# A change to a kernel

A Trainium2 kernel in Tile. Each change is traced through the code before it is run; then its result is given, and at the end why.

## The inputs

From the reference program:

~~~python
D_MODEL = 1024
BATCH = 1
SEQ = 2048
DEPTH = 1
D_INNER = 2 * D_MODEL
M_WIDTH = D_INNER // 2
M_HEADS = 4
M_DV = M_WIDTH // M_HEADS
M_DQK = M_DV // 2
M_QK = M_HEADS * M_DQK
M_CHUNK = 128
GATE_CAP = 15.0
S_WIDTH = D_INNER - M_WIDTH
S_HEADDIM = 64
S_HEADS = S_WIDTH // S_HEADDIM
S_GROUPS = 2
S_STATE = 128
S_CONV = 4
S_CHUNK = 128
S_CONV_CH = S_WIDTH + 2 * S_GROUPS * S_STATE
EPS = 1e-6
IN_SIZES = (M_QK, M_QK, M_WIDTH, M_HEADS, M_HEADS, M_WIDTH, M_WIDTH, S_WIDTH, S_CONV_CH, S_HEADS)
D_IN_PROJ = sum(IN_SIZES)
SPLIT_POINTS = tuple(int(p) for p in np.cumsum(IN_SIZES)[:-1])
kernel_name = "hymba_mlstm_ssd_parallel_heads"
_first_inputs = setup_inputs
~~~

The reference program's inputs, by name, type and shape:

~~~text
x: float32 [1, 2048, 1024]
norm_w: float32 [1, 1024]
w_in: float32 [1, 1024, 6680]
b_igate: float32 [1, 4]
b_fgate: float32 [1, 4]
conv_w: float32 [1, 1536, 4]
conv_b: float32 [1, 1536]
dt_bias: float32 [1, 16]
a_log: float32 [1, 16]
d_skip: float32 [1, 16]
mlstm_norm_w: float32 [1, 1024]
ssd_norm_w: float32 [1, 1024]
w_out: float32 [1, 2048, 1024]
final_norm_w: float32 [1024]
~~~

## The kernel

This version passes the check below.

~~~python
import math
from contextlib import ExitStack
import concourse.bass as bass
import concourse.tile as tile
from concourse import mybir
from concourse._compat import with_exitstack
from concourse.masks import make_identity
F32 = mybir.dt.float32
F32R = mybir.dt.float32r
BF16 = mybir.dt.bfloat16
AF = mybir.ActivationFunctionType
ALU = mybir.AluOpType
PSUM = bass.MemoryType.PSUM
DRAM = bass.MemoryType.DRAM
P = 128
DM = 1024
KT = DM // P
SEQ = 2048
TB = 512
NTB = SEQ // TB
NCH = TB // P
NBLK = SEQ // P
SUP = 2 * TB
NSUP = SEQ // SUP
MH = 4
DV = 256
SH = 16
SG = 2
HPG = SH // SG
HD = 64
GW = HPG * HD
CAP = 15.0
EPS = 1e-6
OFF_Q, OFF_K, OFF_V, OFF_I, OFF_O, OFF_ZM, OFF_ZS, OFF_X, OFF_DT = (
    0, 512, 1024, 2048, 2056, 3080, 4104, 5128, 6664)
OFF_B = OFF_X + 1024
OFF_C = OFF_B + 256
NG = 24
NEG = -1.0e30
NV = DV + 2
QS = float(P) ** -0.5
LOG1P = [2.0 / (2 * i + 1) for i in range(8)]
PHASES = ["h0", "g0", "h1", "h2", "h3", "g1"]
RNAMES = ["R11", "R21", "T2", "T3", "T1", "R22", "T4"]
USE = ["L11", "L12", "S2", "S3", "S1", "S4", "L22"]
def bc(ap, n):
    return ap.unsqueeze(len(ap.shape)).broadcast_to(list(ap.shape) + [n])
def pair_cols(ph):
    n = int(ph[1])
    if ph[0] == "h":
        return [("raw", 0, OFF_Q + n * P, OFF_K + n * P),
                ("raw", 2, OFF_V + n * DV, OFF_V + n * DV + P),
                ("oz", 0, OFF_O + n * DV, OFF_ZM + n * DV),
                ("oz", 1, OFF_O + n * DV + P, OFF_ZM + n * DV + P)]
    return [("conv", 2, OFF_X + n * GW, OFF_X + n * GW + P),
            ("conv", 4, OFF_X + n * GW + 2 * P, OFF_X + n * GW + 3 * P),
            ("conv", 0, OFF_B + n * P, OFF_C + n * P),
            ("zs", 6, OFF_ZS + n * GW, OFF_ZS + n * GW + P),
            ("zs", 8, OFF_ZS + n * GW + 2 * P, OFF_ZS + n * GW + 3 * P)]
@with_exitstack
def hybrid_layer(ctx, tc, x, norm_w, w_in, b_igate, b_fgate, conv_w, conv_b, dt_bias,
                 a_log, d_skip, mlstm_norm_w, ssd_norm_w, w_out, final_norm_w, out):
    nc = tc.nc
    ctx.enter_context(tc.manual_schedule(engines={mybir.EngineType.PE}))
    x, out = x[0], out[0]
    w_in, w_out = w_in[0], w_out[0]
    dram = ctx.enter_context(tc.tile_pool(name="dram", bufs=1, space=DRAM))
    cst = ctx.enter_context(tc.tile_pool(name="cst", bufs=1))
    psp = ctx.enter_context(tc.tile_pool(name="psp", bufs=4, space=PSUM))
    psr = ctx.enter_context(tc.tile_pool(name="psr", bufs=4, space=PSUM))
    sml = ctx.enter_context(tc.tile_pool(name="sml", bufs=1))
    main = ctx.enter_context(tc.tile_pool(name="main", bufs=1))
    def pj_tile():
        return psp.tile([P, TB], F32, tag="pj", name="pj")
    def rc_tile():
        return psr.tile([P, TB], F32, tag="rc", name="rc")
    def mk(shape, tag, bufs, nm, dt=F32):
        small = shape[-1] < 128 and len(shape) < 4 and math.prod(shape[1:]) < 100
        return (sml if small else main).tile(shape, dt, tag=tag, name=nm, bufs=bufs)
    def ot(nm, n=1024):
        return mk([P, SUP + 16], "o", 4, nm)[:, 0:n]
    def wt_(nm):
        return mk([P, 1024], "w", 3, nm)
    def tt_(nm):
        return mk([P, 1024], "t", 1, nm)
    def r2(nm, n=512):
        return mk([P, n], "r2", 6, nm)
    def r1(nm, n=NV):
        return mk([P, 272], "r1", 8, nm)[:, 0:n]
    def r5(nm, n=P):
        return mk([P, n], "r5", 8, nm)
    ident = cst.tile([P, P], F32, name="ident")
    make_identity(nc, ident)
    ones = cst.tile([P, P], F32, name="ones")
    nc.vector.memset(ones, 1.0)
    tri = cst.tile([P, P], F32, name="tri")
    nc.gpsimd.affine_select(out=tri, in_=ones, pattern=[[1, P]], compare_op=ALU.is_ge,
                            fill=0.0, base=0, channel_multiplier=-1)
    maskneg = cst.tile([P, P], F32, name="maskneg")
    nc.vector.tensor_scalar(maskneg, tri, -NEG, NEG, op0=ALU.mult, op1=ALU.add)
    mhalf = cst.tile([P, 1], F32, name="mhalf")
    nc.vector.memset(mhalf, -0.5)
    lns = cst.tile([P, 16], F32, name="lns")[:, 0:1]
    nc.vector.memset(lns, math.log(QS))
    gbias = cst.tile([P, NG], F32, name="gbias")
    abc = cst.tile([P, SH], F32, name="abc")
    dcol = cst.tile([P, SG, HPG // 2], F32, name="dcol")
    cw = cst.tile([P, 12, 4], F32, name="cw")
    cb = cst.tile([P, 12], F32, name="cb")
    nwo = cst.tile([P, 16], F32, name="nwo")
    nwc = cst.tile([P, KT], F32, name="nwc")
    halo = cst.tile([P, 12, 3], F32, name="halo")
    nc.vector.memset(halo, 0.0)
    mcar = cst.tile([MH, 1], F32, name="mcar")
    nc.vector.memset(mcar, 0.0)
    def load_consts():
        nc.sync.dma_start(gbias[:, 0:4], b_igate[0].partition_broadcast(P))
        nc.sync.dma_start(gbias[:, 4:8], b_fgate[0].partition_broadcast(P))
        nc.sync.dma_start(gbias[:, 8:24], dt_bias[0].partition_broadcast(P))
        nc.sync.dma_start(abc, a_log[0].partition_broadcast(P))
        nc.scalar.activation(abc, abc, AF.Exp)
        nc.vector.tensor_scalar_mul(abc, abc, -1.0)
        for i in range(2):
            nc.sync.dma_start(dcol[i * HD:(i + 1) * HD],
                              d_skip[0].rearrange("(g r i) -> i g r", g=SG, i=2)[i].partition_broadcast(HD))
        nc.sync.dma_start(cw, conv_w[0].rearrange("(t p) k -> p t k", p=P))
        nc.sync.dma_start(cb, conv_b[0].rearrange("(t p) -> p t", p=P))
        nc.sync.dma_start(nwo[:, 0:8], mlstm_norm_w[0].rearrange("(t p) -> p t", p=P))
        nc.sync.dma_start(nwo[:, 8:16], ssd_norm_w[0].rearrange("(t p) -> p t", p=P))
        nc.sync.dma_start(nwc, norm_w[0].rearrange("(t p) -> p t", p=P))
        nc.vector.tensor_scalar_mul(cw, cw, 0.5)
        nc.vector.tensor_scalar_mul(cb, cb, 0.5)
        nc.vector.tensor_scalar_mul(nwo[:, 0:8], nwo[:, 0:8], 0.25 * float(DV) ** 0.5)
        nc.vector.tensor_scalar_mul(nwo[:, 8:16], nwo[:, 8:16], 0.5)
    hd = [[dram.tile([P, 6, SUP], F32, name=f"hd{s}_{h}") for h in range(MH)] for s in range(NSUP)]
    gd = [[dram.tile([P, 10, SUP], F32, name=f"gd{s}_{g}") for g in range(SG)] for s in range(NSUP)]
    mixd = [[dram.tile([P, 8, P], F32, name=f"mix{j}_{c}") for c in range(NBLK)] for j in range(2)]
    mrowd = [dram.tile([2, MH, TB], F32, name=f"mrow{b}") for b in range(NTB)]
    arowd = [dram.tile([NCH, SH, P], F32, name=f"arow{b}") for b in range(NTB)]
    sumd = {}
    ymd = [dram.tile([P, DM], F32, name=f"ym{c}") for c in range(NBLK)]
    S = {}
    clock = [0]
    due = []
    hsd = {o: dram.tile([P, 2, 4, TB], F32, name="hs" + o) for o in RNAMES}
    cd = [dram.tile([P, NV], F32, name=f"cd{h}") for h in range(MH)]
    hdd = [dram.tile([P, GW], F32, name=f"hdd{g}") for g in range(SG)]
    wsd = [{o: dram.tile([P, 2, 4, TB], F32, name=f"ws{j}{o}") for o in RNAMES} for j in range(2)]
    S = {}
    clock = [0]
    due = []
    def later(n, fn):
        due.append((clock[0] + n, fn))
    def tick(n=1):
        clock[0] += n
        for t, fn in list(due):
            if t <= clock[0]:
                due.remove((t, fn))
                fn()
    def split(ops, o, src):
        hi, lo = (mk([P, 4, P], "lr", 10, o + k, F32R) for k in "hl")
        v = src.rearrange("p (k c) -> p k c", k=4)
        nc.scalar.copy(hi, v)
        nc.vector.tensor_sub(lo, v, hi.bitcast(F32))
        ops[o] = (hi, lo)
    def left_sums(ops, a, b, save=None):
        lo, up = slice(0, 512), slice(512, 1024)
        split(ops, "L11", a[:, lo])
        yield
        split(ops, "L12", a[:, up])
        yield
        s = mk([P, 1024], "ws", 1, "ls")
        nc.vector.tensor_add(s[:, lo], b[:, lo], b[:, up])
        nc.vector.tensor_sub(s[:, up], s[:, lo], a[:, lo])
        split(ops, "S2", s[:, up])
        yield
        nc.vector.tensor_sub(a[:, lo], a[:, lo], b[:, lo])
        split(ops, "S3", a[:, lo])
        yield
        split(ops, "S1", s[:, lo])
        if save is not None:
            nc.sync.dma_start(save[:, 0, :], s)
        yield
        nc.vector.tensor_sub(a[:, up], a[:, up], s[:, up])
        split(ops, "S4", a[:, up])
        if save is not None:
            nc.sync.dma_start(save[:, 1, :], a)
        yield
        split(ops, "L22", b[:, up])
        yield
    def left_w(ops, s, ca, cb_):
        def wcols(c, r0=0):
            return w_in[r0:, c:c + P].rearrange("(k p) c -> p k c", p=P)
        lo, up = slice(0, 512), slice(512, 1024)
        a = wt_("wa")
        nc.sync.dma_start(a.rearrange("p (k c) -> p k c", k=8), wcols(ca))
        if s == 0:
            b = wt_("wb")
            nc.sync.dma_start(b.rearrange("p (k c) -> p k c", k=8), wcols(cb_))
            yield
            d = sumd[ca] = dram.tile([P, 2, 1024], F32, name=f"sum{ca}")
            yield from left_sums(ops, a, b, d)
            return
        s12 = wt_("s12")
        nc.sync.dma_start(s12, sumd[ca][:, 0, :])
        yield
        split(ops, "L11", a[:, lo])
        yield
        s34 = mk([P, 1024], "ws", 1, "s34")
        nc.sync.dma_start(s34, sumd[ca][:, 1, :])
        split(ops, "L12", a[:, up])
        yield
        split(ops, "S2", s12[:, up])
        yield
        split(ops, "S3", s34[:, lo])
        l22 = r2("l22")
        nc.sync.dma_start(l22.rearrange("p (k c) -> p k c", k=4), wcols(cb_, 512))
        yield
        split(ops, "S1", s12[:, lo])
        yield
        split(ops, "S4", s34[:, up])
        yield
        split(ops, "L22", l22)
        yield
    def left_mix(ops, j, c):
        t = [wt_("mx0"), wt_("mx1")]
        for i in range(2):
            nc.sync.dma_start(t[i].rearrange("p (k c) -> p k c", k=8), mixd[j][c + i])
        yield
        yield from left_sums(ops, *t)
    def product(ps, L, R, start):
        lh, ll = L
        rh, rl = R
        for k in range(4):
            for n, (l, r) in enumerate(((lh, rh), (lh, rl), (ll, rh))):
                nc.tensor.matmul(ps, lhsT=l[:, k, :], rhs=r[:, k, :], start=start and k + n == 0,
                                 stop=k == 3 and n == 2, skip_group_check=True)
    def strassen(L, R, oa, ob, copy):
        pa = pj_tile()
        product(pa, L["L11"], R["R11"], True)
        nc.scalar.copy(oa[0], pa)
        yield
        ps = pj_tile()
        product(ps, L["L12"], R["R21"], True)
        nc.vector.tensor_add(oa[0], ps, oa[0])
        yield
        product(pa, L["S2"], R["T2"], False)
        nc.scalar.copy(ob[0], pa)
        yield
        pd = pj_tile()
        product(pd, L["S3"], R["T3"], True)
        yield
        product(pa, L["S1"], R["T1"], False)
        nc.scalar.copy(ob[1], pa)
        nc.vector.tensor_add(ob[1], pd, ob[1])
        yield
        product(pa, L["S4"], R["R22"], False)
        copy(oa[1], pa)
        yield
        product(pd, L["L22"], R["T4"], False)
        nc.vector.tensor_add(ob[0], pd, ob[0])
    def halves(t, o=0):
        return t[:, o:o + TB], t[:, o + TB:o + SUP]
    def evac_copy(dst, ps):
        nc.scalar.copy(dst, ps)
    def pair(L, R, s, ph, kind, j):
        n = int(ph[1])
        if kind == "conv":
            a, b = ot("ca", SUP + 3), ot("cbt", SUP + 3)
            yield from strassen(L, R, halves(a, 3), halves(b, 3), evac_copy)
            for i, raw in enumerate((a, b)):
                t = (8 + 2 * i + n) if j == 0 else n * 4 + j - 2 + i
                nc.scalar.copy(raw[:, 0:3], halo[:, t, :])
                nc.scalar.copy(halo[:, t, :], raw[:, SUP:SUP + 3])
                dst = tt_("cd")
                nc.scalar.activation(dst, raw[:, 0:SUP], AF.Identity, scale=cw[:, t, 0:1],
                                     bias=cb[:, t:t + 1])
                for q in range(1, 4):
                    nc.vector.scalar_tensor_tensor(dst, raw[:, q:q + SUP], cw[:, t, q:q + 1], dst,
                                                   op0=ALU.mult, op1=ALU.add)
                nc.scalar.activation(raw[:, 0:SUP], dst, AF.Tanh)
                nc.vector.scalar_tensor_tensor(raw[:, 0:SUP], raw[:, 0:SUP], 1.0, dst, op0=ALU.add, op1=ALU.mult)
                nc.sync.dma_start(gd[s][n][:, j + i, :], raw[:, 0:SUP])
            yield
            return
        a, b = ot("oa"), ot("ob")
        if kind == "oz":
            def first(dst, ps):
                nc.scalar.activation(dst, ps, AF.Tanh, scale=0.5)
            yield from strassen(L, R, halves(a), halves(b), first)
            nc.scalar.activation(a[:, 0:TB], a[:, 0:TB], AF.Tanh, scale=0.5)
            t = tt_("tz")
            nc.scalar.activation(t, b, AF.Tanh, scale=0.5)
            nc.vector.scalar_tensor_tensor(b, a, 1.0, b, op0=ALU.add, op1=ALU.mult)
            nc.vector.scalar_tensor_tensor(b, t, 1.0, b, op0=ALU.add, op1=ALU.mult)
            nc.sync.dma_start(hd[s][n][:, 4 + j, :], b)
        elif kind == "raw":
            yield from strassen(L, R, halves(a), halves(b), evac_copy)
            nc.sync.dma_start(hd[s][n][:, j, :], a)
            nc.sync.dma_start(hd[s][n][:, j + 1, :], b)
        else:
            yield from strassen(L, R, halves(a), halves(b), evac_copy)
            for i, z in enumerate((a, b)):
                t = tt_("tz")
                nc.scalar.activation(t, z, AF.Tanh, scale=0.5)
                nc.vector.scalar_tensor_tensor(z, t, 1.0, z, op0=ALU.add, op1=ALU.mult)
                nc.sync.dma_start(gd[s][n][:, j + i, :], z)
        yield
    def out_pair(L, R, j, c):
        a, b = ot("oa"), ot("ob")
        gen = strassen(L, R, halves(a), halves(b), evac_copy)
        for _ in range(4):
            yield next(gen)
        xr = []
        for i in range(2):
            ct = c + i
            src = x[ct * P:(ct + 1) * P, :] if j == 0 else ymd[ct]
            if i == 0:
                t = tt_("xr")
                nc.sync.dma_start(t, src)
                xr.append((t[:, 0:TB], t[:, TB:]))
            else:
                t = [mk([P, 512], "hq", 3, "xr") for _ in range(2)]
                for k in range(2):
                    nc.sync.dma_start(t[k], src[:, k * TB:(k + 1) * TB])
                xr.append(t)
        yield from gen
        for i, t in enumerate((a, b)):
            ct = c + i
            for k in range(2):
                h = t[:, k * TB:(k + 1) * TB]
                (nc.vector if j and i else nc.gpsimd).tensor_add(h, h, xr[i][k])
            if j == 0:
                nc.sync.dma_start(ymd[ct], t)
                continue
            sq = mk([P, 1], "fsq", 2, "fsq")
            nc.scalar.activation(mk([P, DM], "r2", 6, "fj", BF16), t, AF.Square, accum_out=sq)
            nc.gpsimd.tensor_scalar(sq, sq, 1.0 / DM, EPS, op0=ALU.mult, op1=ALU.add)
            nc.gpsimd.tensor_tensor(sq, sq, mhalf, op=ALU.pow)
            nc.vector.scalar_tensor_tensor(t, t, sq, S["fw"], op0=ALU.mult, op1=ALU.mult)
            nc.sync.dma_start(out[ct * P:(ct + 1) * P, :], t)
        yield
    def right_tile(o):
        return tuple(mk([P, 4, TB], o + k, 1, o + k, F32R) for k in "hl")
    def refill(o, d):
        rt = right_tile(o)
        for i in range(2):
            nc.sync.dma_start(rt[i].bitcast(F32), d[o][:, i])
        return rt
    def halves_out(src, dst):
        hi, lo = (mk([P, 512], "hq", 3, "hq" + k, F32R) for k in "hl")
        nc.scalar.copy(hi, src)
        dst(0, hi.bitcast(F32))
        nc.vector.tensor_sub(lo, src, hi.bitcast(F32))
        dst(1, lo.bitcast(F32))
    def tok_norm(r0, nwb, t):
        if r0 is not None:
            nc.sync.dma_start(t, x[r0:r0 + P, :])
        ss = mk([P, 1], "ss", 4, "ss")
        jk = mk([P, DM], "r2", 6, "jk", BF16)
        nc.scalar.activation(jk, t, AF.Square, accum_out=ss)
        nc.gpsimd.tensor_scalar(ss, ss, 1.0 / DM, EPS, op0=ALU.mult, op1=ALU.add)
        nc.gpsimd.tensor_tensor(ss, ss, mhalf, op=ALU.pow)
        if nwb is not None:
            nc.vector.scalar_tensor_tensor(t, t, ss, nwb, op0=ALU.mult, op1=ALU.mult)
        else:
            nc.scalar.activation(t, t, AF.Copy, scale=ss)
    def tok_turn(t):
        q = []
        for kh in range(2):
            ps = rc_tile()
            for k in range(4):
                nc.tensor.transpose(ps[:, k * P:(k + 1) * P], t[:, (kh * 4 + k) * P:(kh * 4 + k + 1) * P], ident)
            q.append(ps)
        return q
    def start_h():
        R = {o: right_tile(o) for o in RNAMES}
        xs = [ot("xs") for _ in range(NCH)]
        xt = [tt_("xt") if c % 2 == 0 else mk([P, HPG, P], "e4", 1, "xt").rearrange("p a b -> p (a b)")
              for c in range(2)]
        nwb = wt_("nwb")
        for c in range(NCH):
            nc.sync.dma_start(xs[c], x[c * P:(c + 1) * P, :])
            if c == 0:
                nc.sync.dma_start(nwb, norm_w[0].partition_broadcast(P))
        yield R
        for c in range(2):
            nc.sync.dma_start(xt[c], x[TB + c * P:TB + (c + 1) * P, :])
        def put(o, c, src):
            hi, lo = (t[:, :, c * P:(c + 1) * P] for t in R[o])
            v = src.rearrange("p (k c) -> p k c", k=4)
            nc.scalar.copy(hi, v)
            nc.vector.tensor_sub(lo, v, hi.bitcast(F32))
        for c in range(NCH):
            tok_norm(None, nwb, xs[c])
            q = tok_turn(xs[c])
            put("R11", c, q[0])
            put("R21", c, q[1])
        for c in range(NCH):
            if c >= 2:
                xt.append(tt_("xt") if c % 2 == 0 else mk([P, HPG, P], "e4", 1, "xt").rearrange("p a b -> p (a b)"))
                nc.sync.dma_start(xt[c], x[TB + c * P:TB + (c + 1) * P, :])
            tok_norm(None, nwb, xt[c])
            q2 = tok_turn(xt[c])
            q1 = tok_turn(xs[c])
            t12, t1, t2 = r2("t12"), r2("t1"), r2("t2")
            nc.scalar.copy(t12, q2[0])
            nc.vector.tensor_sub(t1, t12, q1[0])
            nc.vector.tensor_sub(t2, q2[1], t1)
            put("T2", c, t2)
            nc.vector.tensor_sub(t12, q2[1], t12)
            put("T3", c, t12)
            put("T1", c, t1)
            put("R22", c, q2[1])
            nc.vector.tensor_sub(t2, q1[1], t2)
            put("T4", c, t2)
            yield R
    def sums_out(q, dst):
        def put(o, t):
            halves_out(t, lambda i, v: dst(o, i, v))
        put("R11", q[0, 0])
        yield
        nc.vector.tensor_sub(q[0, 0], q[0, 1], q[0, 0])
        put("T1", q[0, 0])
        yield
        nc.vector.tensor_sub(q[0, 1], q[1, 1], q[0, 1])
        put("T3", q[0, 1])
        yield
        nc.vector.tensor_sub(q[0, 0], q[1, 1], q[0, 0])
        put("T2", q[0, 0])
        yield
        put("R22", q[1, 1])
        yield
        put("R21", q[1, 0])
        yield
        nc.vector.tensor_sub(q[1, 0], q[1, 0], q[0, 0])
        put("T4", q[1, 0])
        yield
    def next_h():
        for c in range(NCH):
            d = slice(c * P, (c + 1) * P)
            e = mk([P, HPG, P], "e4", 1, "qe").rearrange("p a b -> p (a b)")
            q = {(0, 0): e[:, 0:TB], (1, 0): e[:, TB:]}
            for i in range(2):
                if i:
                    for kh in range(2):
                        q[kh, 1] = mk([P, 6, P], "g3", 2, "qg").rearrange("p a b -> p (a b)")[:, 0:TB]
                xt = tt_("xt")
                tok_norm(SUP + i * TB + c * P, None, xt)
                for _ in range(6):
                    yield
                ps = tok_turn(xt)
                for kh in range(2):
                    for k in range(4):
                        m = slice(k * P, (k + 1) * P)
                        nc.scalar.activation(q[kh, i][:, m], ps[kh][:, m], AF.Copy,
                                             scale=nwc[:, kh * 4 + k:kh * 4 + k + 1])
            yield
            def dst(o, i, v):
                nc.sync.dma_start(hsd[o][:, i, :, d], v.rearrange("p (k c) -> p k c", k=4))
            yield from sums_out(q, dst)
    def next_w():
        for j in range(2):
            for k in range(4):
                e = mk([P, HPG, P], "e4", 1, "we").rearrange("p a b -> p (a b)")
                q = {(0, 0): e[:, 0:TB], (1, 0): e[:, TB:]}
                for b in range(2):
                    q[b, 1] = mk([P, 6, P], "g3", 2, "wg").rearrange("p a b -> p (a b)")[:, 0:TB]
                for a in range(2):
                    r = j * 8 + a * 4 + k
                    for b in range(2):
                        u = q[a, b]
                        nc.sync.dma_start(u, w_out[r * P:(r + 1) * P, b * TB:(b + 1) * TB])
                for _ in range(3):
                    yield
                for a in range(2):
                    r = j * 8 + a * 4 + k
                    for b in range(2):
                        nc.scalar.activation(q[a, b], q[a, b], AF.Copy, scale=nwo[:, r:r + 1])
                def dst(o, i, v):
                    nc.sync.dma_start(wsd[j][o][:, i, k, :], v)
                yield from sums_out(q, dst)
    def gates_mm(s, R):
        wg = mk([P, 512], "hq", 3, "wg")[:, 0:16 * NG] if s else r2("wg", 4 * 4 * NG)
        wv = wg.rearrange("p (o k c) -> p o k c", o=4, k=4)
        for o in range(2):
            for c0, w, o0 in ((OFF_I, 8, 0), (OFF_DT, SH, 8)):
                nc.sync.dma_start(wv[:, o, :, o0:o0 + w],
                                  w_in[o * 512:(o + 1) * 512, c0:c0 + w].rearrange("(k p) c -> p k c", p=P))
        nc.vector.tensor_add(wv[:, 2], wv[:, 0], wv[:, 1])
        nc.vector.tensor_scalar_mul(wv[:, 3], wv[:, 0], -1.0)
        if s:
            hi, lo = (mk([P, 512], "hq", 3, "wgs", F32R)[:, 0:16 * NG] for _ in range(2))
        else:
            wh = mk([P, 6, P], "g3", 2, "wgs", F32R).rearrange("p a b -> p (a b)")
            hi, lo = wh[:, 0:16 * NG], wh[:, 16 * NG:32 * NG]
        nc.scalar.copy(hi, wg)
        nc.vector.tensor_sub(lo, wg, hi.bitcast(F32))
        hv, lv = (t.rearrange("p (o k c) -> p o k c", o=4, k=4) for t in (hi, lo))
        yield
        for i, jobs in enumerate((((0, "R11"), (1, "R21")), ((2, "R22"), (3, "T3")))):
            ps = rc_tile()
            for n, (o, r) in enumerate(jobs):
                rh, rl = R[r]
                for k in range(4):
                    p = ps[0:NG, :]
                    nc.tensor.matmul(p, lhsT=hv[:, o, k, :], rhs=rh[:, k, :], start=n == 0 and k == 0, stop=False)
                    nc.tensor.matmul(p, lhsT=hv[:, o, k, :], rhs=rl[:, k, :], start=False, stop=False)
                    nc.tensor.matmul(p, lhsT=lv[:, o, k, :], rhs=rh[:, k, :], start=False, stop=n == 1 and k == 3)
            g = r2("graw") if s else mk([P, 6, P], "g3", 2, "graw").rearrange("p a b -> p (a b)")[:, 0:TB]
            nc.scalar.copy(g[0:NG, :], ps[0:NG, :])
            S["graw", 2 * s + i] = g
            yield
    def gates(b):
        def gt(nm):
            return r5(nm, NCH * 20)
        g24 = S.pop(("graw", b))
        ps = rc_tile()
        for c in range(NCH):
            nc.tensor.transpose(ps[:, c * NG:(c + 1) * NG], g24[0:NG, c * P:(c + 1) * P], ident[0:NG, 0:NG])
        graw = r5("graw2", NCH * NG)
        gv = graw.rearrange("p (c n) -> p c n", n=NG)
        nc.vector.tensor_tensor(gv, ps[:, 0:NCH * NG].rearrange("p (c n) -> p c n", n=NG),
                                gbias.unsqueeze(1).broadcast_to([P, NCH, NG]), op=ALU.add)
        yf, th, e, z = gt("y"), gt("th"), gt("ge"), gt("gz")
        li = mk([P, NCH, MH], "li", 2, "li")
        y = yf.rearrange("p (c n) -> p c n", n=20)
        thv = th[:, 0:NCH * 8].rearrange("p (c n) -> p c n", n=8)
        nc.scalar.activation(thv, gv[:, :, 0:8], AF.Tanh, scale=1.0 / CAP)
        nc.vector.tensor_scalar_mul(li, thv[:, :, 0:4], CAP)
        nc.vector.tensor_scalar_mul(y[:, :, 0:4], thv[:, :, 4:8], -CAP)
        nc.vector.tensor_copy(y[:, :, 4:20], gv[:, :, 8:24])
        nc.vector.scalar_tensor_tensor(e, yf, -1.0, yf, op0=ALU.mult, op1=ALU.max)
        nc.scalar.activation(e, e, AF.Exp, scale=-1.0)
        nc.vector.tensor_scalar_add(z, e, 2.0)
        nc.vector.reciprocal(z, z)
        nc.vector.tensor_mul(z, z, e)
        z2, pl = gt("gz2"), gt("gpl")
        nc.vector.tensor_mul(z2, z, z)
        nc.vector.tensor_scalar_mul(pl, z2, LOG1P[7])
        for i in range(6, 0, -1):
            nc.vector.scalar_tensor_tensor(pl, pl, LOG1P[i], z2, op0=ALU.add, op1=ALU.mult)
        nc.vector.scalar_tensor_tensor(pl, pl, LOG1P[0], z, op0=ALU.add, op1=ALU.mult)
        sp = mk([P, NCH, 20], "sp", 3, "sp")
        nc.vector.scalar_tensor_tensor(sp.rearrange("p c n -> p (c n)"), yf, 0.0, pl,
                                       op0=ALU.max, op1=ALU.add)
        csf = gt("cs")
        cs = csf.rearrange("p (c n) -> p c n", n=20)
        nc.vector.tensor_scalar_mul(cs[:, :, 0:4], sp[:, :, 0:4], -1.0)
        nc.vector.tensor_mul(cs[:, :, 4:20], sp[:, :, 4:20],
                             abc.unsqueeze(1).broadcast_to([P, NCH, SH]))
        yield
        ps = rc_tile()
        n = NCH * 20
        nc.tensor.matmul(ps[:, 0:n], lhsT=tri, rhs=csf, start=True, stop=True)
        nc.tensor.matmul(ps[:, 128:128 + n], lhsT=ones, rhs=csf, start=True, stop=True)
        cum = mk([P, NCH, 20], "cum", 3, "cum")
        nc.vector.tensor_copy(cum.rearrange("p c n -> p (c n)"), ps[:, 0:n])
        totf = gt("tot")
        tot = totf.rearrange("p (c n) -> p c n", n=20)
        nc.vector.tensor_copy(totf, ps[:, 128:128 + n])
        yield
        ps = rc_tile()
        for c in range(NCH):
            nc.tensor.transpose(ps[0:SH, c * P:(c + 1) * P], cum[:, c, 4:20], ident)
        aT = r2("aT")[0:SH, :]
        nc.vector.tensor_copy(aT, ps[0:SH, :])
        nc.sync.dma_start(arowd[b].rearrange("c h l -> h c l"), aT.rearrange("h (c l) -> h c l", l=P))
        rows = []
        for src in (lambda c: cs[:, c, 0:4], lambda c: li[:, c, :], lambda c: cum[:, c, 0:4]):
            ps = rc_tile()
            for c in range(NCH):
                nc.tensor.transpose(ps[0:MH, c * P:(c + 1) * P], src(c), ident)
            t = r2("grow")[0:MH, :]
            nc.vector.tensor_copy(t, ps[0:MH, :])
            rows.append(t)
        yield
        lfT, liT, bT = rows
        mp = mk([MH, NCH], "mp", 1, "mp")
        nc.vector.tensor_copy(mp[:, 0:1], mcar)
        nc.vector.tensor_tensor_scan(lfT, lfT, liT, mcar, op0=ALU.add, op1=ALU.max)
        mT = lfT
        nc.vector.tensor_copy(mp[:, 1:NCH], mT.rearrange("h (c l) -> h c l", l=P)[:, 0:NCH - 1, P - 1])
        nc.vector.tensor_copy(mcar, mT[:, TB - 1:TB])
        nc.vector.tensor_sub(bT, bT, mT)
        nc.sync.dma_start(mrowd[b][0], bT)
        nc.vector.tensor_tensor(liT.rearrange("h (c l) -> h c l", l=P),
                                bT.rearrange("h (c l) -> h c l", l=P), bc(mp, P), op=ALU.add)
        nc.scalar.activation(liT, liT, AF.Exp)
        nc.sync.dma_start(mrowd[b][1], liT)
        yield
        ps = rc_tile()
        for c in range(NCH):
            nc.tensor.transpose(ps[:, c * MH:(c + 1) * MH], mT[:, c * P:(c + 1) * P], ident[0:MH, 0:MH])
        emj = mk([P, NCH, MH], "emj", 3, "emj")
        nc.scalar.activation(emj.rearrange("p c h -> p (c h)"), ps[:, 0:NCH * MH], AF.Exp, scale=-2.0)
        u = mk([P, NCH, MH], "u", 3, "u")
        nc.vector.tensor_sub(u, li, cum[:, :, 0:4])
        dend = mk([P, NCH, SH], "dend", 3, "dend")
        nc.vector.tensor_sub(dend, tot[:, :, 4:20], cum[:, :, 4:20])
        nc.scalar.activation(dend, dend, AF.Exp)
        nc.vector.tensor_mul(dend, dend, sp[:, :, 4:20])
        cdec = mk([P, NCH, SH], "cdec", 3, "cdec")
        nc.scalar.activation(cdec, tot[:, :, 4:20], AF.Exp)
        S["g", b] = dict(sp=sp, cum=cum, emj=emj, u=u, dend=dend, cdec=cdec)
        yield
    def rec_head(s, h):
        seq = [(2 * s + i, c) for i in range(2) for c in range(NCH)]
        L = {}
        def load(n):
            b, c = seq[n]
            o = (b % 2) * TB + c * P
            t = r2("hin").rearrange("p (a l) -> p a l", a=4)
            nc.sync.dma_start(t, hd[s][h][:, 0:4, o:o + P])
            nmi = r1("nmi", 2 * P).rearrange("p (a l) -> p a l", a=2)
            nc.sync.dma_start(nmi, mrowd[b][:, h, c * P:(c + 1) * P].partition_broadcast(P))
            L["in", n] = (t, nmi)
        def scores(n):
            b, c = seq[n]
            G = S["g", b]
            t, nmi = L["in", n]
            E = r5("E")
            nc.vector.scalar_tensor_tensor(E, nmi[:, 0, :], G["u"][:, c, h:h + 1], maskneg,
                                           op0=ALU.add, op1=ALU.min)
            nc.scalar.activation(E, E, AF.Exp, bias=lns)
            w = mk([P, 1], "wt", 2, "w")
            nc.scalar.activation(w, nmi[:, 0, P - 1:P], AF.Exp, bias=G["u"][:, c, h:h + 1])
            qp = r5("qp")
            nc.vector.scalar_tensor_tensor(qp, t[:, 0, :], QS, nmi[:, 1, :], op0=ALU.mult, op1=ALU.mult)
            ps = rc_tile()
            nc.tensor.matmul(ps[:, 0:P], lhsT=t[:, 1, :], rhs=t[:, 0, :], start=True, stop=True)
            for i in range(1, 4):
                nc.tensor.transpose(ps[:, i * P:(i + 1) * P], t[:, i, :], ident)
            st = r5("st")
            nc.vector.tensor_mul(st, ps[:, 0:P], E)
            kw = r5("kw")
            nc.scalar.activation(kw, ps[:, P:2 * P], AF.Copy, scale=w)
            vt = r1("vt")
            nc.gpsimd.memset(vt[:, DV:DV + 1], 1.0)
            nc.gpsimd.memset(vt[:, DV + 1:NV], 0.0)
            nc.scalar.copy(vt[:, 0:DV], ps[:, 2 * P:4 * P])
            L["s", n] = (st, kw, vt, qp)
        def memory(n):
            b, c = seq[n]
            G = S["g", b]
            st, kw, vt, qp = L.pop(("s", n))
            t, nmi = L.pop(("in", n))
            C = S.get("C")
            nps = rc_tile()
            nc.tensor.matmul(nps[:, 0:NV], lhsT=st, rhs=vt, start=True, stop=C is None)
            if C is not None:
                nc.tensor.matmul(nps[:, 0:NV], lhsT=qp, rhs=C, start=False, stop=True)
            cps = rc_tile()
            nc.tensor.matmul(cps[:, 0:NV], lhsT=kw, rhs=vt, start=True, stop=True)
            if C is None:
                C = S["C"] = mk([P, GW], "H", 1, "C")[:, 0:NV]
                nc.vector.tensor_copy(C, cps[:, 0:NV])
            else:
                nc.vector.scalar_tensor_tensor(C, C, nmi[:, 1, P - 1:P], cps[:, 0:NV],
                                               op0=ALU.mult, op1=ALU.add)
            dn = mk([P, 1], "dn", 3, "dn")
            nc.vector.tensor_copy(dn, nps[:, DV:DV + 1])
            nc.vector.scalar_tensor_tensor(dn, dn, dn, G["emj"][:, c, h:h + 1],
                                           op0=ALU.mult, op1=ALU.max)
            mx = r1("mx")[:, 0:DV]
            sq = mk([P, 1], "sq", 3, "sq")
            nc.scalar.activation(mk([P, DV], "r5", 8, "sj", BF16), nps[:, 0:DV], AF.Square, accum_out=sq)
            nc.scalar.copy(mx, nps[:, 0:DV])
            nc.gpsimd.tensor_scalar(sq, dn, DV * EPS, sq, op0=ALU.mult, op1=ALU.add)
            nc.gpsimd.tensor_tensor(sq, sq, mhalf, op=ALU.pow)
            nc.gpsimd.tensor_scalar_mul(mx, mx, sq)
            L["m", n] = mx
        def gate(n):
            b, c = seq[n]
            g = r1("g", 2 * P).rearrange("p (a l) -> p a l", a=2)
            o = (b % 2) * TB + c * P
            nc.sync.dma_start(g, hd[s][h][:, 4:6, o:o + P])
            L["gt", n] = g
        def turn(n):
            b, c = seq[n]
            mx = L.pop(("m", n))
            g = L.pop(("gt", n))
            ps = rc_tile()
            for i in range(2):
                nc.tensor.transpose(ps[:, i * P:(i + 1) * P], mx[:, i * P:(i + 1) * P], ident)
            nc.vector.tensor_mul(g, ps[:, 0:2 * P].rearrange("p (a l) -> p a l", a=2), g)
            nc.sync.dma_start(mixd[0][b * NCH + c][:, 2 * h:2 * h + 2, :], g)
        load(0)
        yield
        S["C"] = None
        if s:
            C = S["C"] = mk([P, GW], "H", 1, "C")[:, 0:NV]
            nc.sync.dma_start(C, cd[h])
        yield
        scores(0)
        load(1)
        load(2)
        yield
        for n in range(len(seq)):
            if n:
                turn(n - 1)
            if n + 1 < len(seq):
                scores(n + 1)
            memory(n)
            if s == 0 and n + 1 == len(seq):
                nc.sync.dma_start(cd[h], S["C"])
            if n + 3 < len(seq):
                load(n + 3)
            gate(n)
            yield
        turn(len(seq) - 1)
        yield
    def rec_group(s, g):
        seq = [(2 * s + i, c) for i in range(2) for c in range(NCH)]
        hs = slice(g * HPG, (g + 1) * HPG)
        ws = slice(4 + g * HPG, 4 + (g + 1) * HPG)
        v3 = "p (r e) -> p r e"
        L = {}
        def load(n):
            b, c = seq[n]
            o = (b % 2) * TB + c * P
            t = mk([P, 6, P], "g3", 2, "gin")
            nc.sync.dma_start(t, gd[s][g][:, 0:6, o:o + P])
            L["in", n] = t
        def decay(n):
            b, c = seq[n]
            G = S["g", b]
            E = mk([P, HPG, P], "e4", 1, "E")
            nc.sync.dma_start(E, arowd[b][c, hs, :].partition_broadcast(P))
            for r in range(HPG):
                k = 4 + g * HPG + r
                nc.vector.tensor_scalar(E[:, r, :], E[:, r, :], G["cum"][:, c, k:k + 1], 0.0,
                                        op0=ALU.subtract, op1=ALU.min)
            nc.scalar.activation(E, E, AF.Exp)
            ea = r2("ea").rearrange("p (a l) -> p a l", a=4)
            for i in range(2):
                nc.sync.dma_start(ea[i * HD:(i + 1) * HD],
                                  arowd[b][c, g * HPG + i:(g + 1) * HPG:2, :].partition_broadcast(HD))
            nc.scalar.activation(ea, ea, AF.Exp)
            L["E", n] = (E, ea)
        def tokens(n):
            b, c = seq[n]
            G = S["g", b]
            t = L["in", n]
            cps = rc_tile()
            nc.tensor.matmul(cps[:, 0:P], lhsT=t[:, 0, :], rhs=t[:, 1, :], start=True, stop=True)
            nc.tensor.transpose(cps[:, P:2 * P], t[:, 0, :], ident)
            xps = rc_tile()
            for i in range(4):
                nc.tensor.transpose(xps[:, i * P:(i + 1) * P], t[:, 2 + i, :], ident)
            bt = r5("bt")
            nc.scalar.copy(bt, cps[:, P:2 * P])
            xw = r2("xw")
            nc.vector.tensor_tensor(xw.rearrange(v3, e=HD), xps.rearrange(v3, e=HD),
                                    bc(G["dend"][:, c, hs], HD), op=ALU.mult)
            xdt = r2("xdt")
            nc.vector.tensor_tensor(xdt.rearrange(v3, e=HD), xps.rearrange(v3, e=HD),
                                    bc(G["sp"][:, c, ws], HD), op=ALU.mult)
            cbm = r5("cbm")
            nc.vector.tensor_mul(cbm, cps[:, 0:P], tri)
            E = L["E", n][0]
            nc.vector.tensor_mul(E, E, cbm.unsqueeze(1).broadcast_to([P, HPG, P]))
            L["a", n] = (bt, xdt, xw)
        def states(n):
            b, c = seq[n]
            G = S["g", b]
            t = L.pop(("in", n))
            bt, xdt, xw = L["a", n]
            ea = L["E", n][1]
            H = S.get("H")
            y = r2("y").rearrange("p (a l) -> p a l", a=4)
            for i in range(4):
                nc.scalar.activation(y[:, i, :], t[:, 2 + i, :], AF.Copy, scale=dcol[:, g, i:i + 1])
            if H is not None:
                ops = rc_tile()
                for i in range(4):
                    nc.tensor.matmul(ops[:, i * P:(i + 1) * P], lhsT=H[:, i * P:(i + 1) * P],
                                     rhs=t[:, 1, :], start=True, stop=True)
                nc.vector.tensor_mul(ea, ops.rearrange("p (a l) -> p a l", a=4), ea)
                nc.vector.tensor_add(y, y, ea)
                nc.gpsimd.tensor_tensor(H.rearrange(v3, e=HD), H.rearrange(v3, e=HD),
                                        bc(G["cdec"][:, c, hs], HD), op=ALU.mult)
            L["y", n] = y
        def update(n):
            bt, xdt, xw = L["a", n]
            H = S.get("H")
            sps = rc_tile()
            nc.tensor.matmul(sps, lhsT=bt, rhs=xw, start=True, stop=True)
            if H is None:
                H = S["H"] = mk([P, GW], "H", 1, "H")
                nc.vector.tensor_copy(H, sps)
            else:
                nc.vector.tensor_add(H, H, sps)
        def outs(n):
            b, c = seq[n]
            bt, xdt, xw = L.pop(("a", n))
            E, ea = L.pop(("E", n))
            y = L.pop(("y", n))
            yps = rc_tile()
            for r in range(HPG):
                o = (r % 2) * HD
                nc.tensor.matmul(yps[o:o + HD, (r // 2) * P:(r // 2 + 1) * P],
                                 lhsT=xdt[:, r * HD:(r + 1) * HD], rhs=E[:, r, :],
                                 start=True, stop=True, tile_position=(0, o))
            z = r2("z").rearrange("p (a l) -> p a l", a=4)
            o = (b % 2) * TB + c * P
            nc.sync.dma_start(z, gd[s][g][:, 6:10, o:o + P])
            nc.vector.tensor_add(y, yps.rearrange("p (a l) -> p a l", l=P), y)
            nc.vector.tensor_mul(y, y, z)
            nc.gpsimd.tensor_mul(z, y, y)
            nc.gpsimd.tensor_add(z[:, 0:2, :], z[:, 0:2, :], z[:, 2:4, :])
            q = r5("q")
            nc.gpsimd.tensor_add(q, z[:, 0, :], z[:, 1, :])
            L["q", n] = (q, y)
        def norm(n):
            q, y = L.pop(("q", n))
            ps = rc_tile()
            nc.tensor.matmul(ps[:, 0:1], lhsT=q, rhs=ones[:, 0:1], start=True, stop=True)
            r = mk([P, 1], "rn", 3, "r")
            nc.vector.tensor_scalar(r, ps[:, 0:1], 0.25 / GW, EPS, op0=ALU.mult, op1=ALU.add)
            nc.gpsimd.tensor_tensor(r, r, mhalf, op=ALU.pow)
            dg = r5("dg")
            nc.gpsimd.tensor_scalar_mul(dg, ident, r)
            L["r", n] = (dg, y)
        def spread(n):
            b, c = seq[n]
            dg, y = L.pop(("r", n))
            ps = rc_tile()
            nc.tensor.matmul(ps[:, 0:P], lhsT=ones, rhs=dg, start=True, stop=True)
            nc.vector.tensor_tensor(y, ps[:, 0:P].unsqueeze(1).broadcast_to([P, 4, P]), y, op=ALU.mult)
            nc.sync.dma_start(mixd[1][b * NCH + c][:, 4 * g:4 * g + 4, :], y)
        load(0)
        decay(0)
        yield
        S["H"] = None
        if s:
            H = S["H"] = mk([P, GW], "H", 1, "H")
            nc.sync.dma_start(H, hdd[g])
        yield
        tokens(0)
        load(1)
        yield
        for n in range(len(seq)):
            if n:
                norm(n - 1)
            states(n)
            yield
            if n:
                spread(n - 1)
            update(n)
            if s == 0 and n + 1 == len(seq):
                nc.sync.dma_start(hdd[g], S["H"])
            outs(n)
            if n + 1 < len(seq):
                decay(n + 1)
                yield
                tokens(n + 1)
                if n + 2 < len(seq):
                    load(n + 2)
            yield
        yield
        norm(len(seq) - 1)
        yield
        spread(len(seq) - 1)
        yield
    def rec(s, ph):
        return rec_head(s, int(ph[1])) if ph[0] == "h" else rec_group(s, int(ph[1]))
    NREC = {"h": 11, "g": 28}
    class Weave:
        def __init__(self):
            self.g, self.n, self.done, self.i, self.total = None, 0, 0, 0, 1
        def set(self, g, n, total):
            self.finish()
            self.g, self.n, self.done, self.i, self.total = g, n, 2, 0, total
            next(g)
        def to(self):
            self.i += 1
            i = max(0, self.i - 3)
            while self.g is not None and self.done < self.n and self.done * (self.total - 3) < i * self.n:
                next(self.g, None)
                self.done += 1
        def finish(self):
            if self.g is not None:
                for _ in self.g:
                    pass
            self.g = None
    wv = Weave()
    jobs = [dict(s=s, ph=ph, pc=pc) for s in range(NSUP) for ph in PHASES for pc in pair_cols(ph)]
    jobs += [dict(j=j, c=c) for j in range(2) for c in range(0, NBLK, 2)]
    for n, jb in enumerate(jobs):
        jb["stage"] = jb["s"] if "s" in jb else 2 + jb["j"]
        jb["L"] = {}
        last = n + 1 == len(jobs)
        jb["new"] = n == 0 or jobs[n - 1]["stage"] != jb["stage"]
        if "s" in jb:
            jb["left"] = left_w(jb["L"], jb["s"], *jb["pc"][2:])
        else:
            jb["left"] = left_mix(jb["L"], jb["j"], jb["c"])
    refs = [None, hsd, wsd[0], wsd[1]]
    Rs = [dict() for _ in refs]
    def begin(n):
        if n >= len(jobs):
            return
        jb = jobs[n]
        R = Rs[jb["stage"]]
        if "s" in jb:
            kind, j = jb["pc"][0:2]
            jb["gen"] = pair(jb["L"], R, jb["s"], jb["ph"], kind, j)
        else:
            jb["gen"] = out_pair(jb["L"], R, jb["j"], jb["c"])
    SEQ7 = ["R21", "T2", "T3", "T1", None, "R22", "T4"]
    order = [0, 0]
    for n in range(len(jobs)):
        order += [n, n] + [n + 1] * (n + 1 < len(jobs)) + [n] + [n + 1] * (n + 1 < len(jobs)) + [n, n]
    ahead = [0]
    def left():
        if ahead[0] < len(order):
            next(jobs[order[ahead[0]]]["left"])
            ahead[0] += 1
    def load(n):
        if n < len(jobs):
            next(jobs[n]["left"])
    plan = {}
    def step(n, o):
        left()
        if n + 1 < len(jobs) and jobs[n + 1]["new"]:
            st = jobs[n + 1]["stage"]
            Rs[st][o] = refill(o, refs[st])
        tick()
        for t in [k for k in plan if k <= clock[0]]:
            for g in plan.pop(t):
                next(g, None)
        wv.to()
    def at(off, g):
        plan.setdefault(clock[0] + off, []).append(g)
    first = start_h()
    Rs[0].update(next(first))
    load(0)
    gm0 = gates_mm(0, Rs[0])
    next(first)
    left()
    left()
    begin(0)
    next(jobs[0]["gen"])
    next(first)
    left()
    next(gm0)
    load_consts()
    load(1)
    for n, jb in enumerate(jobs):
        g = jb["gen"]
        if n + 1 < len(jobs) and jobs[n + 1]["new"] and "s" in jobs[n + 1]:
            S["gm"] = gates_mm(jobs[n + 1]["s"], Rs[jobs[n + 1]["stage"]])
            next(S["gm"])
        if jb["new"] and "s" in jb:
            s = jb["s"]
            gm = S.pop("gm") if s else gm0
            if s:
                at(1, gm)
            at(3 if s else 6, gm)
            S["gq", s] = [gates(2 * s), gates(2 * s + 1)]
            for off in (3, 7, 9, 11, 13):
                at(off, S["gq", s][0])
            for off in (15, 19, 21, 23, 25):
                at(off, S["gq", s][1])
        if n == 0:
            next(g)
            next(first)
            next(gm0)
            next(first)
            left()
            left()
            step(n, "R21")
        more = n + 1 < len(jobs)
        next(g)
        step(n, "T2")
        next(g)
        step(n, "T3")
        if more:
            begin(n + 1)
            next(jobs[n + 1]["gen"])
            load(n + 2)
            step(n + 1, "R11")
        next(g)
        step(n, "T1")
        if more:
            next(jobs[n + 1]["gen"])
            step(n + 1, "R21")
        ends = "s" in jb and (not more or jobs[n + 1].get("ph") != jb["ph"])
        if ends:
            pre = rec(jb["s"], jb["ph"])
            next(pre)
        next(g)
        step(n, "R22")
        next(g)
        step(n, "T4")
        next(g, None)
        if ends:
            nxt = [k for k in jobs[n + 1:] if k.get("ph") == jobs[n + 1].get("ph") and k["stage"] == jobs[n + 1]["stage"]]
            wv.set(pre, NREC[jb["ph"][0]], 7 * len(nxt) if "s" in jobs[n + 1] else 42)
            if jb["ph"] == "h1":
                bgq = next_w() if jb["s"] else next_h()
                total = 80 if jb["s"] else 84
                for i in range(total):
                    at(3 + i * 76 // total, bgq)
        if jb["stage"] == 2 and n + 1 < len(jobs) and jobs[n + 1]["stage"] == 3:
            wv.finish()
            for k in range(8):
                tick()
            fw = mk([P, HPG, P], "e4", 1, "fw").rearrange("p a b -> p (a b)")
            nc.sync.dma_start(fw, final_norm_w.partition_broadcast(P))
            S["fw"] = fw
_INS = ['x', 'norm_w', 'w_in', 'b_igate', 'b_fgate', 'conv_w', 'conv_b', 'dt_bias', 'a_log',
        'd_skip', 'mlstm_norm_w', 'ssd_norm_w', 'w_out', 'final_norm_w']
def kernel(**inputs):
    import numpy as np
    import concourse.bacc as bacc
    from concourse.bass_utils import run_bass_kernel_spmd
    nc = bacc.Bacc("TRN2", target_bir_lowering=False, num_devices=1, dynamic_dma_scratch_size=256)
    arrays, args = {}, []
    for name in _INS:
        a = np.ascontiguousarray(inputs[name])
        arrays[f"in_{name}"] = a
        args.append(nc.dram_tensor(f"in_{name}", a.shape, mybir.dt.from_np(a.dtype),
                                   kind="ExternalInput").ap())
    args.append(nc.dram_tensor("out_0", (1, SEQ, DM), F32, kind="ExternalOutput").ap())
    with tile.TileContext(nc) as tc:
        hybrid_layer(tc, *args)
    r = run_bass_kernel_spmd(nc, [arrays], core_ids=[0])
    return r.results[0]["out_0"]
~~~

## The check

Each version is built for the chip and then run in the instruction-level simulator with its race detector on. The run must end, and the outputs must be finite and agree with the reference within bounds. A version can fail by a data race, a semaphore race, a deadlock, NaN or inf, wrong values, a read of memory that it has not written, or a refusal by the build. The simulator fills memory that was never written with NaN and refuses most reads of bytes that still belong to an earlier tile. Tile gives a tile its slot at its first write; tiles of one tag take their slots in the order in which the code first writes them, while other ready work may be reordered; a deadlock over slots is found when the kernel is built. The race detector takes semaphore waits and drains, with what follows from them, as order. Queue order serves between TensorE's matmuls and transposes, except in the row-tile case below; on another engine it does not order a compute instruction's write after an earlier compute instruction's read, whatever the distance. It also counts as data races, when nothing orders them, two engines on one PSUM bank and 32-partition quadrant, reads included; two matmuls from different row tiles of one tiling mode into one bank and quadrant; and two Pool instructions in which different Q7 cores both read or both write the same 16 partitions, the cores being counted from each operand's start partition. A wait on an engine's compute instruction covers its earlier compute instructions. Most reads of SBUF or PSUM bytes last written under another tensor's name are refused, padding included.

## Change 1, to the kernel above

~~~diff
--- before.py
+++ after.py
@@ -78,7 +78,7 @@
         small = shape[-1] < 128 and len(shape) < 4 and math.prod(shape[1:]) < 100
         return (sml if small else main).tile(shape, dt, tag=tag, name=nm, bufs=bufs)
     def ot(nm, n=1024):
-        return mk([P, SUP + 16], "o", 4, nm)[:, 0:n]
+        return mk([P, SUP + 16], "o", 5, nm)[:, 0:n]
     def wt_(nm):
         return mk([P, 1024], "w", 3, nm)
     def tt_(nm):
@@ -158,7 +158,7 @@
                 due.remove((t, fn))
                 fn()
     def split(ops, o, src):
-        hi, lo = (mk([P, 4, P], "lr", 10, o + k, F32R) for k in "hl")
+        hi, lo = (mk([P, 4, P], "lr", 8, o + k, F32R) for k in "hl")
         v = src.rearrange("p (k c) -> p k c", k=4)
         nc.scalar.copy(hi, v)
         nc.vector.tensor_sub(lo, v, hi.bitcast(F32))
@@ -865,7 +865,7 @@
         yield
     def rec(s, ph):
         return rec_head(s, int(ph[1])) if ph[0] == "h" else rec_group(s, int(ph[1]))
-    NREC = {"h": 11, "g": 28}
+    NREC = {"h": 12, "g": 29}
     class Weave:
         def __init__(self):
             self.g, self.n, self.done, self.i, self.total = None, 0, 0, 0, 1
~~~

### Trace

1. Hunk 1: `ot` tag "o" in pool `main` goes from 4 to 5 slots of `[P, SUP + 16]` fp32, 4160 B each. Hunk 2: tag "lr" goes from 10 to 8 slots of `[P, 4, P]`, 2048 B each, so 5 hi/lo pairs become 4. Hunk 3: `NREC` goes from 11/28 to 12/29, which changes how many `next` calls `Weave.to` makes and their pacing.

2. Space: growth is 4160 − 4096 = 64 B per partition. Main: o 20800, w 12288, t 4096, r2 12288, r1 8704, r5 4096, lr 16384, ws 4096, hq 6144, e4 4096, g3 6144, H 2048, fourteen right tiles 114688; sum 215872. Pool `sml` with 32 B rounding: r5 3072 plus the small tags 4544 = 7616. Pool `cst`: 2880. Total 226368. The Trainium skill (SBUF) gives 224 KiB active, 229376; `dynamic_dma_scratch_size=256` replaces the usual scratch, leaving 229120. About 2752 B remain. It fits.

3. lr order: are pairs first written in the order the products use them? `order` is 0,0 then 0,0,1,0,1,0,0, giving L11, L12, S2, S3, L11', S1, L12', S4, L22. The loop issues T2, T3, next R11, T1, next R21, R22, T4. The two orders are the same.

4. lr depth. Start: splits 1 and 2, `begin(0)` and product 1, split 3. Loop n=0: `next(g)` is product 2, then `left()` twice and `step(n, "R21")` make splits 4, 5, 6. Split 6 takes the slot of pair 2, whose product is already traced. Then product 3, split 7; product 4, split 8; product 5 (next R11), split 9; product 6, split 10. Middle trip: T4 of job 0 is product 9, then split 13; T2 of job 1 is product 10, then split 14. Split k always follows product k−4, so exactly 4 pairs are enough. At the end `order` runs out and `left` does nothing. PE keeps program order, and product k−4 needs no later split, so no cycle forms.

5. Does a split block on something held by that chain? `b` of job n+1 may wait for a "w" slot until S4 of job n, but L11' and L12' read only `a`; `b` is first needed at S2'. "ws" is taken at S2' after S4 of the previous job in `left_sums`; in super-block 1 `s34` asks for it at L12', before that S4, but is first read at S3'. Closed.

6. o with 5 slots: `xs` holds four and `oa` of job 0 gets the fifth, so it no longer waits for `xs`. Slices remain `[:, 0:n]` of tiles written before read. Looser only.

7. NREC: `rec_head` yields 3 + 8 + 1 = 12 times; `rec_group` yields 3 + 23 + 3 = 29. The old values left the last segment to `finish`. Now `to` reaches the end, and `finish` loops over an exhausted generator, which is harmless. `next(self.g, None)` never raises.

8. Pacing, the tight place: `rec_group(0,1)` beside `gates(2)` and `gates(3)`. done = ceil(29·i'/25) against ceil(28·i'/25). "sp", "cum", "dend", "cdec" have 3 slots, so b=3 needs those of b=0. `gates(3)` starts at step 15 with done = 13; `tokens(3)` is call 12 and `states(3)` is call 13, both traced. `cum` was last read in `decay(3)`, call 11. Closed; the new pace is never slower.

9. Tag "r2", 6 slots: `lfT` is held from step 21 to its transposes at step 25. New pace: call 24 (`tokens(7)`) falls at step 23 and call 25 (`states(7)`) at step 24. Live and bound to later PE work can be `lfT`, y6, ea7, xw, xdt, l22, so y7 may wait. Does a PE instruction before the release need y7? The `ops` matmuls need H and `t`; `nc.vector.tensor_mul(ea, ops..., ea)` frees the bank without y. The transposes of `mT` then free `lfT`. No cycle. `liT` and `bT` leave through DVE, ACT and DMA work alone.

10. Tag "e4": `next_h` and `next_w` start 3 steps after `wv.set` for h1, which finishes `rec_group` g0, and end by step 79 of 91, before g1's `decay(0)`. NREC does not move them. `rec_head` uses neither e4, g3 nor hq.

11. Data order: `rec` begins before its phase's last pair is fully traced, but `load(0)` reads only `hd[:, 0:4]` or `gd[:, 0:6]`, which earlier pairs have stored, and the rest of `rec` follows the last pair; it begins at least 26 steps after the gates begin (last at 25), so `S["g", b]` and `mrowd` exist. `mixd[1]` is complete by 42 of 56 steps of stage 2, ahead of the stage 3 loads.

12. Forecast: no fault found. The riskiest new access is split k reusing pair k−4; it closes on `step` calling `left()` only after `next(g)` has issued product k−4. The remaining risk is a slot cycle under the shifted weave.

Verdict before the run: it passes the check (chance of passing: 86 in 100).

### Result

The version deadlocked.

~~~text
DeadlockException: Deadlock detected!
Tile E_7640 (needed by I-7641, InstDMACopy from kernel.py::729) is waiting for a slot of tag 'e4' of pool 'main' (bufs=1); all of that tag's slots are held by E_7473.
Tile gin_7672 (needed by I-7673, InstDMACopy from kernel.py::723) is waiting for a slot of tag 'g3' of pool 'main' (bufs=2); all of that tag's slots are held by gin_7402, gin_7524.
Tile wa_8038 (needed by I-8039, InstDMACopy from kernel.py::196) is waiting for a slot of tag 'w' of pool 'main' (bufs=3); all of that tag's slots are held by s12_7277, s12_7610, wa_7608.
Tile C_8595 (needed by I-8596, InstDMACopy from kernel.py::693) is waiting for a slot of tag 'H' of pool 'main' (bufs=1); all of that tag's slots are held by H_7454.
Tile aT_7548 (needed by I-7549, InstTensorCopy from kernel.py::567) is waiting for a slot of tag 'r2' of pool 'main' (bufs=6); all of that tag's slots are held by ea_7484, graw_7308, l22_7383, xdt_7519, xw_7517, y_7421.
Tile rc_7572 (needed by I-7573, InstMatmult from kernel.py::818) is waiting for a slot of tag 'rc' (without tag= or offset=, a tile's tag is its name) of pool 'psr' (bufs=4); all of that tag's slots are held by rc_7543, rc_7551, rc_7558, rc_7565.
Tile L22h_7612 (needed by I-7614, InstTensorCopy from kernel.py::163) is waiting for a slot of tag 'lr' of pool 'main' (bufs=8); all of that tag's slots are held by L11h_7417, L11l_7418, L12h_7503, L12l_7504, S1h_7441, S1l_7442, S4h_7539, S4l_7540.
Tile s34_7884 (needed by I-7885, InstDMACopy from kernel.py::210) is waiting for a slot of tag 'ws' of pool 'main' (bufs=1); all of that tag's slots are held by s34_7501.
If the tiles on a line above must be live at the same time, raise bufs= for their tag or give some of them another tag.
  line 1027, in kernel: with tile.TileContext(nc) as tc:
~~~

## Trying a fix

The message is a ring through `gates(2)`, segment three. `aT_7548` needs an r2 slot; they hold `graw` of block 3, `l22_7383`, y of chunk 0, and ea, xw and xdt of chunk 1. Its bank and the three `grow` banks fill rc, so the matmul of `norm(0)`, `rc_7572` at line 818, stops PE. The y, ea, xw, xdt and `graw` need later PE work. `l22` needs `L22h_7612`, whose lr slot waits for the L11 product, traced after that `norm`. Hunk 2 set it off: with ten slots that split waited only for the S3 product, traced before it. `NREC` gives call 7 at step 9 at either value. Restoring lr would need 4096 B against 2752 free. A repair must keep `l22` out of r2; tag "hq" has the same size.

~~~diff
--- before.py
+++ after.py
@@ -214,5 +214,5 @@
         yield
         split(ops, "S3", s34[:, lo])
-        l22 = r2("l22")
+        l22 = mk([P, 512], "hq", 3, "l22")
         nc.sync.dma_start(l22.rearrange("p (k c) -> p k c", k=4), wcols(cb_, 512))
         yield
~~~

`aT` gets the sixth r2 slot, leaves by DMA and lets the rows and `norm(0)` proceed. For `gates(3)`, lfT, y6, ea7, xw7, xdt7 and y7 make six. In hq, the first `l22` can follow `wg`, freed without PE; later only one is live, leaving two slots for `halves_out`. `next_h` ends before, and `out_pair` uses hq after. Space is unchanged. A hidden ring elsewhere, from eight lr slots or the pace, is the remaining risk. Chance of passing: 86 in 100.

The patched version passed the check.

The run confirms that the build now orders the whole program and the outputs pass; it was not run on a chip. The patch cures the fault and keeps all three hunks. "lets the rows and `norm(0)` proceed" is too short: the slot that `aT` leaves serves only the first `grow` row. The other two rows still hold two rc banks, but two banks are free, so `norm(0)`, `states(1)`, `spread(0)` and `update(1)` can run and free the r2 slots of y and xw for them. It gives up a free "hq" slot while `l22` lives. "A repair must keep `l22` out of r2" is too strong: a seventh r2 slot costs 2048 B of about 2752 free, though no run tested it.

## Why change 1 failed

Rule: where `manual_schedule` fixes TensorE's order, a slot's release must not wait on TensorE work placed behind a TensorE instruction that cannot run until that slot is free, directly or through PSUM banks. It follows from the slot message and from `manual_schedule` on PE. Before the change, the fifth lr pair let the L22 split run on a product already passed, so `l22` left r2 in time.

On a chip. The build stops while the instructions are being ordered, so no program exists and nothing reaches a chip.

The trace in hindsight. Step 4 went wrong. "PE keeps program order, and product k−4 needs no later split, so no cycle forms" treated lr alone. It assumed that product k−4 could always be reached, though `norm(0)` with its `rc_tile()` stands before it.

Step 12 repeats the error: "it closes on `step` calling `left()` only after `next(g)` has issued product k−4" gives the order of tracing, which does not show that PE can reach that product.

Step 5 asked what blocks a split, never what waits for one.

Step 9 had the right tag and even listed `l22`, but looked only at the later steps, around `lfT`. The first `aT` of this super-block comes at offset 9 of `for off in (3, 7, 9, 11, 13)`, after six group calls. Counting r2 and rc together there, with the lr wait of the L22 split that frees `l22`, would have shown the cycle.

Step 7's yield counts hold. At step 9 the old and new `NREC` give the same count, ceil(6.72) = ceil(6.96) = 7, so the pace did not cause this.

To carry over. When a change takes slots from a tag, find the TensorE work that each write into that tag now waits for, and check each tile whose release waits on such a write. At every woven step, count that tile's tag together with the PSUM slots that in-order TensorE work needs before it reaches the instruction that frees the slot.
